# A change to a kernel

A Trainium2 kernel in Tile. Each change is traced through the code before it is run; then its result is given, and at the end why.

## The inputs

From the reference program:

~~~python
D_MODEL = 1024
BATCH = 1
SEQ = 256
DEPTH = 2
SGU_CHUNK = 128
SGU_GROUPS = 4
SGU_WIDTH = 512
SGU_GROUP_W = SGU_WIDTH // SGU_GROUPS
SSM_WIDTH = 512
SSM_GROUP = 16
SSM_GROUPS = SSM_WIDTH // SSM_GROUP
SSM_STATE = 64
DT_MIN = 0.001
DT_MAX = 0.1
ATT_HEADS = 8
HEAD_DIM = 64
ATT_WIDTH = ATT_HEADS * HEAD_DIM
MOBA_BLOCK = 256
MOBA_TOPK = 3
Q_CHUNK = 128
N_BRANCH = 3
IN_COLS = 2 * SGU_WIDTH + SSM_WIDTH + 3 * ATT_WIDTH + N_BRANCH * D_MODEL
D_FF = -(-8 * D_MODEL // (3 * 256)) * 256
DN_ALPHA = (2 * DEPTH) ** 0.25
DN_BETA = (8 * DEPTH) ** -0.25
LN_EPS = 1e-5
NEG_INF = -1e30
kernel_name = "gated_hybrid_gmlp_s5_moba_deepnorm"
~~~

The reference program's inputs, by name, type and shape:

~~~text
x: float32 [1, 256, 1024]
w_in: float32 [2, 1024, 6144]
sgu_ln_g: float32 [2, 512]
sgu_ln_b: float32 [2, 512]
sgu_w: float32 [2, 4, 128, 128]
sgu_b: float32 [2, 4, 128]
ssm_lambda_re: float32 [2, 32, 64]
ssm_lambda_im: float32 [2, 32, 64]
ssm_log_dt: float32 [2, 32]
ssm_b_re: float32 [2, 32, 64, 16]
ssm_b_im: float32 [2, 32, 64, 16]
ssm_c_re: float32 [2, 32, 16, 64]
ssm_c_im: float32 [2, 32, 16, 64]
ssm_d: float32 [2, 512]
glu_w: float32 [2, 512, 512]
glu_b: float32 [2, 512]
w_branch_a: float32 [2, 512, 1024]
w_branch_b: float32 [2, 512, 1024]
w_branch_c: float32 [2, 512, 1024]
w_out: float32 [2, 1024, 1024]
ln1_g: float32 [2, 1024]
ln1_b: float32 [2, 1024]
ffn_w1: float32 [2, 1024, 2816]
ffn_w3: float32 [2, 1024, 2816]
ffn_w2: float32 [2, 2816, 1024]
ln2_g: float32 [2, 1024]
ln2_b: float32 [2, 1024]
~~~

## The kernel

This version passes the check below. Parts that the changes do not touch are left out, as marked.

~~~python
import math
from collections import deque
from contextlib import ExitStack
import concourse.bass as bass
import concourse.tile as tile
from concourse import mybir
from concourse._compat import with_exitstack
from concourse.masks import make_identity
F32 = mybir.dt.float32
F32R = mybir.dt.float32r
I32 = mybir.dt.int32
AF = mybir.ActivationFunctionType
OP = mybir.AluOpType
AX = mybir.AxisListType
P = 128
D = 1024
S = 256
DEPTH = 2
KD = D // P
FFT = 22
ALPHA = (2 * DEPTH) ** 0.25
EPS = 1e-5
GC = 0.044715
GS = math.sqrt(2.0 / math.pi)
# ... lines 25 to 40 stand in the diff
    plan += [("in_as", 3072 + D + 512 * c, q) for c in range(2) for q in range(4)]
    plan += [("glu", m, 0) for m in range(2)]
# ... lines 43 to 59 stand in the diff
class Weights:
    def __init__(self, nc, pool, wts):
        self.nc, self.pool, self.wts = nc, pool, wts
        self.n = DEPTH * NPC
        self.raw, self.split = {}, {}
        self.nr = self.ns = self.at = 0
    def _raw(self, upto):
        while self.nr < min(upto, self.n):
            t = self.pool.tile([P, 1024], F32, tag="raw", name=f"raw{self.nr}", bufs=RAW)
            self.nc.sync.dma_start(t, self.wts[self.nr])
            self.raw[self.nr] = t
            self.nr += 1
    def _split(self, upto):
        nc = self.nc
        while self.ns < min(upto, self.n):
            i = self.ns
            self._raw(i + 1)
            t = self.raw.pop(i)
# ... lines 78 to 84 stand in the diff
            self._raw(i + 1 + LOOK_RAW)
    def get(self, what):
        assert PLAN[self.at % NPC][0] == what, (PLAN[self.at % NPC], what)
        self._split(self.at + 1 + LOOK_SP)
        r = self.split.pop(self.at)
        self.at += 1
        return r
@with_exitstack
def tile_hybrid_trunk(ctx: ExitStack, tc: tile.TileContext, x, xt, wts, prm, sbc, sgw, sgb, lng, sgl, out):
    nc = tc.nc
    V, A, G, T_ = nc.vector, nc.scalar, nc.gpsimd, nc.tensor
# ... lines 96 to 109 stand in the diff
    prs = cp.tile([P, 56 * DEPTH], F32, name="prs")
    nc.sync.dma_start(prs, prm)
    xtmp = [wp.tile([P, 1024], F32, tag="raw", name=f"xt{i}", bufs=RAW) for i in range(2)]
    for t in range(2):
        nc.sync.dma_start(xtmp[t], xt[t])
    W._raw(2)
    ident = cp.tile([P, P], F32, name="ident")
    make_identity(nc, ident)
    dist = cp.tile([P, 384], F32, name="dist")
    G.iota(dist[:, 0:128], pattern=[[-1, 128]], base=0, channel_multiplier=1, allow_small_or_imprecise_dtypes=True)
    G.iota(dist[:, 128:384], pattern=[[-1, 256]], base=128, channel_multiplier=1, allow_small_or_imprecise_dtypes=True)
    G.affine_select(dist[:, 0:128], dist[:, 0:128], pattern=[[-1, 128]], compare_op=OP.is_ge, fill=BIG,
                    base=0, channel_multiplier=1)
    G.affine_select(dist[:, 128:384], dist[:, 128:384], pattern=[[-1, 256]], compare_op=OP.is_ge, fill=BIG,
                    base=128, channel_multiplier=1)
    mhalf = cp.tile([P, 1], F32, name="mhalf")
    G.memset(mhalf, -0.5)
    def split_x(src, t, k0):
        hi = xT[:, 0, k0:k0 + 4, t * P:(t + 1) * P]
        A.activation(hi, src, AF.Copy)
        V.tensor_tensor(xT[:, 1, k0:k0 + 4, t * P:(t + 1) * P], src, hi.bitcast(F32), OP.subtract)
# ... lines 131 to 133 left out
    W._split(2)
    for t in range(2):
        nc.sync.dma_start(xres[t], x[t])
    NS = DEPTH * 16
    par = {n: cp.tile([P, NS], F32, name="par_" + n) for n in ("r", "c", "s", "cr", "ci")}
    d_half = cp.tile([P, 4 * DEPTH], F32, name="d_half")
    gb_half = cp.tile([P, 4 * DEPTH], F32, name="gb_half")
    def ssm_params():
# ... lines 142 to 144 left out
        scr = work("gq", name="scr", bufs=3)
# ... lines 146 to 152 left out
        ta, tb, tcc, td, te, dt, th, em, two, sn = (free.pop() for _ in range(10))
        ti = free.pop().bitcast(I32)
        magic = 12582912.0
        def horner(o, z, cs):
            ts(o, z, cs[0], OP.mult)
            for c in cs[1:]:
                stt(o, o, c, z, OP.add, OP.mult)
        def exp_parts(z):
            ts(ta, z, 89.0, OP.min, -104.0, OP.max)
            ts(tb, ta, 1.0 / math.log(2.0), OP.mult, magic, OP.add)
            ts(tb, tb, magic, OP.subtract)
            stt(ta, tb, -0.693359375, ta, OP.mult, OP.add)
            stt(ta, tb, 2.12194440e-4, ta, OP.mult, OP.add)
            horner(em, ta, [1.0 / math.factorial(k) for k in range(8, 0, -1)])
            ts(tb, tb, 128.0, OP.min, -127.0, OP.max)
            ts(ti, tb, 127.0, OP.add, 8388608.0, OP.mult)
            return ti.bitcast(F32)
        two = exp_parts(ldt)
        stt(dt, em, 1.0, two, OP.add, OP.mult)
# ... lines 172 to 174 left out
        stt(par["r"], em, 1.0, two, OP.add, OP.mult)
        tt(em, em, two, OP.mult)
        stt(em, two, 1.0, em, OP.subtract, OP.add)
        ts(ta, th, 0.5, OP.mult)
        ts(tb, ta, 1.0 / math.pi, OP.mult, magic, OP.add)
        ts(tb, tb, magic, OP.subtract)
        for c in (3.140625, 9.67502593994140625e-4, 1.509957990978376432e-7):
            stt(ta, tb, -c, ta, OP.mult, OP.add)
# ... lines 183 to 185 left out
        stt(sn, sn, 1.0, ta, OP.add, OP.mult)
        horner(td, tb, [(-1) ** k / f(2 * k) for k in range(8, 0, -1)])
        stt(td, td, 1.0, sn, OP.add, OP.mult)
        ts(par["s"], td, 2.0, OP.mult)
        stt(sn, sn, -2.0, sn, OP.mult, OP.mult)
        ts(par["c"], sn, 1.0, OP.add)
        tt(em, em, par["c"], OP.mult)
        tt(em, em, sn, OP.add)
# ... lines 194 to 196 left out
        tt(ta, ta, tb, OP.add)
        V.reciprocal(te, ta)
        tt(ta, em, lre, OP.mult)
        tt(tb, td, lim, OP.mult)
        tt(ta, ta, tb, OP.add)
        tt(par["cr"], ta, te, OP.mult)
        tt(ta, td, lre, OP.mult)
        tt(tb, em, lim, OP.mult)
        tt(ta, ta, tb, OP.subtract)
        tt(par["ci"], ta, te, OP.mult)
    ssm_params()
    cpad = cp.tile([P, 2, 16, 32], F32, name="cpad")
    G.memset(cpad, 0.0)
    def mm(o, l, r, start, stop):
        T_.matmul(o, l, r, start=start, stop=stop, skip_group_check=True)
    def mm3(o, wh, wl, ah, al, start, stop, w_moves):
        prods = ((wh, ah), (wh, al), (wl, ah))
# ... lines 214 to 225 stand in the diff
            h, l = pcs[q]
            for kk in range(2):
                k = 2 * q + kk
                mm3(outs[t], h[:, 512 * kk:512 * kk + 512], l[:, 512 * kk:512 * kk + 512],
                    lhs(0, k, t), lhs(1, k, t), k == 0, k == ktiles - 1, True)
        if order == "kt":
            for q in range(npc):
# ... lines 233 to 244 stand in the diff
        return xT[:, part, k, t * P:(t + 1) * P]
    def w_stationary(what, o):
        h, l = W.get(what)
        for k in range(KD):
            mm3(o, h[:, P * k:P * k + P], l[:, P * k:P * k + P], xT[:, 0, k, :], xT[:, 1, k, :],
                k == 0, k == KD - 1, False)
        tick()
    def gelu2(o, src, half=False):
        shp = list(src.shape)
        sqv = work("gq", name="gq", bufs=3)[:, :math.prod(shp[1:])]
        if len(shp) == 3:
            sqv = sqv.rearrange("p (a b) -> p a b", a=shp[1])
        A.activation(sqv, src, AF.Square, scale=math.sqrt(GC * (4 if half else 1)))
# ... lines 258 to 280 stand in the diff
            V.scalar_tensor_tensor(y[:, c], y[:, c], rs, gb[1][:, c], OP.mult, OP.add)
            if last:
# ... lines 283 to 289 stand in the diff
    def bcast(dst, src, n):
        nc.sync.dma_start(dst, bass.AP(tensor=src.tensor, offset=src.offset, ap=[[0, P], [1, n]]))
    def br_tiles(name):
        return [sp.tile([P, 4, S], F32R, tag="br" + s, name=name + s, bufs=2) for s in "hl"]
    def ssm_prep(l):
        bst = work("tg", name="bst", bufs=4).rearrange("p (c i h) -> p c i h", c=2, i=16)
        nc.sync.dma_start(bst.rearrange("p c i h -> p (c i h)"), sbc[l, 0])
        cst = work("tg", name="cst", bufs=4).rearrange("p (c i h) -> p c i h", c=2, i=16)
        nc.sync.dma_start(cst.rearrange("p c i h -> p (c i h)"), sbc[l, 1])
        bb = sp.tile([P, 2, 16, 32], F32, tag="kT", name="bb")
        G.memset(bb, 0.0)
        bq = work("gq", (P, 2, 16, 16), name="bq", bufs=3)
        lc = slice(16 * l, 16 * l + 16)
        bc = {n: par[n][:, lc].unsqueeze(2).to_broadcast([P, 16, 16]) for n in ("cr", "ci")}
        for c in range(2):
            G.tensor_tensor(bq[:, 0], bst[:, 0], bc["cr" if c == 0 else "ci"], OP.mult)
            G.tensor_tensor(bq[:, 1], bst[:, 1], bc["ci" if c == 0 else "cr"], OP.mult)
            for q in range(2):
                pr = slice(64 * q, 64 * q + 64)
                G.tensor_tensor(bb[pr, c, :, 16 * q:16 * q + 16], bq[pr, 0], bq[pr, 1],
                                OP.subtract if c == 0 else OP.add)
        tab = sp.tile([P, 16, 2, P], F32, tag="tab", name="tab")
# ... lines 312 to 314 left out
        while m < P:
            w = min(16, 256 // m)
            for i in range(0, 16, w):
                ii = slice(i, i + w)
                cm = tab[:, ii, 0:1, m - 1:m].to_broadcast([P, w, 2, m])
                sm = tab[:, ii, 1:2, m - 1:m].to_broadcast([P, w, 2, m])
                n = tab[:, ii, :, m:2 * m]
                u = sp.tile([P, 512], F32, tag="tabt", name="tabt", bufs=1)[:, :w * 2 * m]
                u = u.rearrange("p (i c t) -> p i c t", i=w, c=2)
                E = V if l == 0 and (i // w) % 2 == 0 else G
                E.tensor_tensor(u, tab[:, ii, :, 0:m], sm, OP.mult)
                E.tensor_tensor(n, tab[:, ii, :, 0:m], cm, OP.mult)
                E.tensor_tensor(n[:, :, 0], n[:, :, 0], u[:, :, 1], OP.subtract)
                E.tensor_tensor(n[:, :, 1], n[:, :, 1], u[:, :, 0], OP.add)
            m *= 2
        for c in range(2):
            for q in range(2):
                G.tensor_scalar(cpad[64 * q:64 * q + 64, c, :, 16 * q:16 * q + 16], cst[64 * q:64 * q + 64, c],
                                0.5 if c == 0 else -0.5, None, OP.mult)
# ... lines 334 to 340 stand in the diff
                V.tensor_tensor(bt[1][:, c], b, bt[0][:, c].bitcast(F32), OP.subtract)
# ... lines 342 to 347 stand in the diff
        sg_b = work("tg", name="sg_b", bufs=4)
        bcast(sg_g, sgl[l, 0], 512)
        bcast(sg_b, sgl[l, 1], 512)
        wtr = sp.tile([P, 4, P], F32, tag="wtr", name="wtr")
        nc.sync.dma_start(wtr, sgw[l])
        G.affine_select(wtr, wtr, pattern=[[0, 4], [1, P]], compare_op=OP.is_ge, fill=0.0,
# ... lines 354 to 380 stand in the diff
            cs = [tab[:, i, c, :].unsqueeze(1).unsqueeze(1).to_broadcast([P, 2, 2, P]) for c in range(2)]
            a1 = work("sa", (P, 2, 2, P))
            a2 = work("sb", (P, 2, 2, P))
            v = work("sv", (P, 2, 2, P))
            b = b.rearrange("p c (h s) -> p c h s", h=2)
            V.tensor_tensor(a1, b, cs[0], OP.mult)
            V.tensor_tensor(a2, b, cs[1], OP.mult)
            G.tensor_tensor(v[:, 0], a1[:, 0], a2[:, 1], OP.add)
            G.tensor_tensor(v[:, 1], a1[:, 1], a2[:, 0], OP.subtract)
            ss[i] = (cs, v)
        def ssm_scan(i):
            cs, v = ss[i]
            g = work("sg", (P, 2, 2, P), bufs=1)
            rb = par["r"][:, 16 * l + i:16 * l + i + 1].to_broadcast([P, P])
            for c in range(2):
                V.tensor_tensor_scan(g[:, c, 0], rb, v[:, c, 0], 0.0, OP.mult, OP.add)
            ini = sp.tile([P, 2, 2], F32, tag="ini", name="ini", bufs=2)
            e = g[:, :, 0, P - 1]
            V.tensor_scalar(ini[:, 0], e, tab[:, i, 1, P - 1:P], None, OP.mult)
            V.scalar_tensor_tensor(ini[:, 1, 0:1], e[:, 0:1], tab[:, i, 0, P - 1:P], ini[:, 0, 1:2], OP.mult, OP.subtract)
            V.scalar_tensor_tensor(ini[:, 1, 1:2], e[:, 1:2], tab[:, i, 0, P - 1:P], ini[:, 0, 0:1], OP.mult, OP.add)
            for c in range(2):
                V.tensor_tensor_scan(g[:, c, 1], rb, v[:, c, 1], ini[:, 1, c:c + 1], OP.mult, OP.add)
            a1 = work("sa", (P, 2, 2, P))
            a2 = work("sb", (P, 2, 2, P))
            h = work("sv", (P, 2, 2, P))
            V.tensor_tensor(a1, g, cs[0], OP.mult)
            V.tensor_tensor(a2, g, cs[1], OP.mult)
            G.tensor_tensor(h[:, 0], a1[:, 0], a2[:, 1], OP.subtract)
            G.tensor_tensor(h[:, 1], a1[:, 1], a2[:, 0], OP.add)
            ss[i] = h
        ys = {}
        def ssm_y(i):
# ... lines 414 to 420 stand in the diff
                          tile_position=(0, 32 * r))
            if r == 3:
                xh = work("gx", (P, S), bufs=1)
                dd = d_half[:, 4 * l + j:4 * l + j + 1]
# ... lines 425 to 446 stand in the diff
        brc = br_tiles("brc")
        at, atp = {}, {}
# ... lines 449 to 455 stand in the diff
            V.scalar_tensor_tensor(sc, dist, -(2.0 ** -(h + 1)), b[:, 0:384], OP.mult, OP.add)
            st = sp.tile([P, 3, 2], F32, tag="ast", name="ast", bufs=2)
            seg = [sc[:, 0:128], sc[:, 128:384]]
            for i in range(2):
                V.tensor_reduce(st[:, 0, i:i + 1], seg[i], AX.X, OP.max, negate=True)
            for i in range(2):
                A.activation(seg[i], seg[i], AF.Exp, bias=st[:, 0, i:i + 1], accum_out=st[:, 1, i:i + 1])
            V.reciprocal(st[:, 2], st[:, 1])
            for i in range(2):
                G.tensor_scalar(seg[i], seg[i], st[:, 2, i:i + 1], None, OP.mult)
            at[h] = sc
# ... lines 467 to 479 stand in the diff
            T_.matmul(po[:, 0:256], vt[0][:, hc], pt[:, 0:256], start=True, stop=False, skip_group_check=True,
                      tile_position=tp)
            T_.matmul(po[:, 128:256], vt[1][:, hc], pt[:, 256:384], start=False, stop=True, skip_group_check=True,
                      tile_position=tp)
# ... lines 484 to 538 stand in the diff
                A.activation(g, pg[t], AF.Tanh, scale=0.5)
                tg.append(g)
            return tg
        def merge(t, c, tg, ps, first):
            cc = slice(512 * c, 512 * c + 512)
            if first:
                V.scalar_tensor_tensor(merged[t][:, cc], tg, 1.0, ps, OP.add, OP.mult)
            else:
                V.scalar_tensor_tensor(tg, tg, 1.0, ps, OP.add, OP.mult)
# ... lines 548 to 571 stand in the diff
                    mm3(b[:, m, :], h_[:, c0:c0 + P], l_[:, c0:c0 + P], zt[0][:, k, :], zt[1][:, k, :],
                        k == 0, k == 3, False)
            t = work("gq", (P, 2, S), name="gl", bufs=3)
            for m in range(2):
                mi = 2 * m2 + m
                A.activation(t[:, m], b[:, m], AF.Tanh, scale=0.5, bias=gb_half[:, 4 * l + mi:4 * l + mi + 1])
            mc = slice(2 * m2, 2 * m2 + 2)
# ... lines 579 to 621 stand in the diff
        for i in range(2):
            bcast(gb2[i], lng[l, 1, i], D)
        def swi(o, p1, p3):
            t = work("sa", name="swt")
            V_in = t.rearrange("p (a b) -> p a b", a=p1.shape[1]) if len(p1.shape) == 3 else t
            A.activation(V_in, p1, AF.Tanh, scale=0.5)
            V.scalar_tensor_tensor(V_in, V_in, 1.0, p1, OP.add, OP.mult)
            V.tensor_tensor(o, V_in, p3, OP.mult)
        hT = {}
# ... lines 631 to 639 stand in the diff
            hh = work("sb", name="hh")
# ... lines 641 to 668 stand in the diff
            if i % 2 == 0:
                hc = br_tiles("hc")
            hh = work("sb", (P, 2, S), name="hh2")
            swi(hh, pp[0], pp[1])
            s = slice(2 * (i % 2), 2 * (i % 2) + 2)
            A.activation(hc[0][:, s, :], hh, AF.Copy, scale=0.5)
# ... lines 675 to 695 stand in the diff
    a = {k: np.asarray(v) for k, v in inp.items()}
    f = np.float32
    r = {}
    x = a["x"][0]
    r["x"] = np.ascontiguousarray(x.reshape(2, P, D))
    r["xt"] = np.ascontiguousarray(x.reshape(2, P, KD, P).transpose(0, 3, 2, 1).reshape(2, P, D))
    wts = np.empty((DEPTH * NPC, P, 1024), f)
    n = 0
    def act_st(w, c, q):
        return w[256 * q:256 * q + 256, c:c + 512].reshape(2, P, 512).transpose(1, 0, 2).reshape(P, 1024)
    def w_st(w, c):
        return w[:, c:c + P].reshape(-1, P, P).transpose(1, 0, 2).reshape(P, -1)
    for l in range(DEPTH):
        for what, c, q in PLAN:
            if what == "in_as":
                v = act_st(a["w_in"][l], c, q)
            elif what == "in_ws":
                v = w_st(a["w_in"][l], c)
            elif what in ("bra", "brb", "brc"):
                v = act_st(a["w_branch_" + what[2]][l], c, q)
            elif what == "glu":
                v = np.concatenate([w_st(a["glu_w"][l], P * (2 * c + m)) for m in range(2)], 1)
            elif what == "out":
                v = act_st(a["w_out"][l], c, q)
            elif what in ("w1as", "w3as"):
                v = act_st(a["ffn_" + what[:2]][l], c, q)
            elif what in ("w1", "w3"):
                v = w_st(a["ffn_" + what][l], P * c)
# ... lines 724 to 728 left out
    def states(z):
        return z.reshape(DEPTH, 16, P).transpose(2, 0, 1).reshape(P, DEPTH * 16)
    def chans(z):
        return z.reshape(DEPTH, 4, P).transpose(2, 0, 1).reshape(P, DEPTH * 4)
# ... lines 733 to 735 left out
    b = np.stack([a["ssm_b_re"], a["ssm_b_im"]], 1).reshape(DEPTH, 2, 16, P, 16).transpose(0, 3, 1, 2, 4)
    c = np.stack([a["ssm_c_re"], a["ssm_c_im"]], 1).reshape(DEPTH, 2, 16, 2, 16, 64)
    c = c.transpose(0, 3, 5, 1, 2, 4).reshape(DEPTH, P, 2, 16, 16)
    r["sbc"] = np.ascontiguousarray(np.stack([b, c], 1).reshape(DEPTH, 2, P, 512))
    r["sgw"] = np.ascontiguousarray(a["sgu_w"].transpose(0, 3, 1, 2))
    r["sgb"] = np.ascontiguousarray(a["sgu_b"].reshape(DEPTH, 512))
# ... lines 742 to 745 left out
def kernel(**inputs):
# ... lines 747 to 753 left out
    for name in _ARGS:
        v = data[name]
        arrays[f"in_{name}_dram"] = v
        args.append(nc.dram_tensor(f"in_{name}_dram", v.shape, _mybir.dt.from_np(v.dtype), kind="ExternalInput").ap())
    args.append(nc.dram_tensor("out_0_dram", (S, D), _mybir.dt.float32, kind="ExternalOutput").ap())
# ... lines 759 to 761 left out
    return r.results[0]["out_0_dram"].reshape(1, S, D)
~~~

## The check

Each version is built for the chip and then run in the instruction-level simulator with its race detector on. The run must end, and the outputs must be finite and agree with the reference within bounds. A version can fail by a data race, a semaphore race, a deadlock, NaN or inf, wrong values, a read of memory that it has not written, or a refusal by the build. The simulator fills memory that was never written with NaN and refuses most reads of bytes that still belong to an earlier tile. Tile gives a tile its slot at its first write; tiles of one tag take their slots in the order in which the code first writes them, while other ready work may be reordered; a deadlock over slots is found when the kernel is built.

## Change 1, to the kernel above

~~~diff
--- before.py
+++ after.py
@@ -25,16 +25,23 @@
 BIG = 2.56e32
 RAW, NSP = 4, 6
 LOOK_RAW, LOOK_SP = 4, 2
-POOL_LO = 0
+SSM_AT, SSM_STEP = 8, 2.7
+ATT_AT, ATT_STEP, ATT_LAG = 24, 1.7, 1.5
+ON_POOL = (2, 3, 72, 73)
+MANUAL = True
+W2_STEP = (3, 2, 2, 2, 2, 2, 2, 2, 1)
+def on_pool(i):
+    i %= NPC
+    return i in ON_POOL or 8 <= i < 56 and i % 3 == 2
 def piece_plan():
     plan = []
     plan += [("in_as", 2560, q) for q in range(4)]
     plan += [("in_ws", 1024 + P * m, 0) for m in range(4)]
+    plan += [("in_as", 512, q) for q in range(4)]
+    plan += [("in_ws", P * m, 0) for m in range(4)]
     plan += [("in_ws", 2048 + P * m, 0) for m in range(4)]
     plan += [("in_ws", 1536 + P * m, 0) for m in range(4)]
-    plan += [("in_as", 512, q) for q in range(4)]
-    plan += [("in_ws", P * m, 0) for m in range(4)]
-    for b in (2, 0):
+    for b in (0, 2):
         for c in range(2):
             plan += [("in_as", 3072 + b * D + 512 * c, q) for q in range(4)]
             plan += [("br" + "abc"[b], 512 * c, q) for q in range(2)]
@@ -43,17 +50,13 @@
     plan += [("brb", 512 * c, q) for c in range(2) for q in range(2)]
     plan += [("out", 512 * c, q) for c in range(2) for q in range(4)]
     plan += [("w1as", 0, q) for q in range(4)] + [("w3as", 0, q) for q in range(4)]
-    w2next = 0
+    done = 0
     for i in range(9):
         m = 4 + 2 * i
         plan += [("w1", m, 0), ("w1", m + 1, 0), ("w3", m, 0), ("w3", m + 1, 0)]
-        if i == 0:
-            plan += [("w2", kk, 0) for kk in range(4)]
-            w2next = 4
-        else:
-            plan += [("w2", kk, 0) for kk in range(w2next, w2next + 2)]
-            w2next += 2
-    plan += [("w2", kk, 0) for kk in range(w2next, FFT)]
+        plan += [("w2", kk, 0) for kk in range(done, done + W2_STEP[i])]
+        done += W2_STEP[i]
+    plan += [("w2", kk, 0) for kk in range(done, FFT)]
     return plan
 PLAN = piece_plan()
 NPC = len(PLAN)
@@ -78,7 +81,7 @@
             hi = self.pool.tile([P, 1024], F32R, tag="whi", name=f"whi{i}", bufs=NSP)
             lo = self.pool.tile([P, 1024], F32R, tag="wlo", name=f"wlo{i}", bufs=NSP)
             nc.scalar.activation(hi, t, AF.Copy)
-            eng = nc.gpsimd if POOL_LO and i % POOL_LO == POOL_LO - 1 else nc.vector
+            eng = nc.gpsimd if on_pool(i) else nc.vector
             eng.tensor_tensor(lo, t, hi.bitcast(F32), OP.subtract)
             self.split[i] = (hi, lo)
             self.ns += 1
@@ -96,14 +99,18 @@
     cp = ctx.enter_context(tc.tile_pool(name="cp", bufs=1))
     wp = ctx.enter_context(tc.tile_pool(name="wp", bufs=1))
     sp = ctx.enter_context(tc.tile_pool(name="sp", bufs=1))
-    ps_acc = ctx.enter_context(tc.tile_pool(name="psacc", bufs=4, space=bass.MemoryType.PSUM))
-    ps_mm = ctx.enter_context(tc.tile_pool(name="psmm", bufs=4, space=bass.MemoryType.PSUM))
+    psum = ctx.enter_context(tc.tile_pool(name="pp", bufs=1, space=bass.MemoryType.PSUM))
     def work(tag, shape=(P, 512), name=None, bufs=2):
         return sp.tile(list(shape), F32, tag=tag, name=name or tag, bufs=bufs)
-    def acc(name):
-        return ps_acc.tile([P, 512], F32, tag="acc", name=name)
-    def mmb(name):
-        return ps_mm.tile([P, 512], F32, tag="mm", name=name)
+    if MANUAL:
+        ctx.enter_context(tc.manual_schedule())
+    turn = {}
+    def bank(group, name):
+        n = turn.get(group, 0)
+        turn[group] = n + 1
+        return psum.tile([P, 512], F32, tag=f"b{group[n % len(group)]}", name=name)
+    AS, WS, SD, PY, ACC = (0, 1, 2), (3, 4), (5, 6), (7,), (0, 1, 2, 7)
+    FF, XT, PV = (3, 4, 5, 6), (3, 4), (4,)
     W = Weights(nc, wp, wts)
     xT = cp.tile([P, 2, KD, S], F32R, name="xT")
     xres = [cp.tile([P, D], F32, name=f"xres{t}") for t in range(2)]
@@ -214,12 +221,15 @@
         for n, (w, a) in enumerate(prods):
             l, r = (a, w) if w_moves else (w, a)
             mm(o, l, r, start and n == 0, stop and n == 2)
-    side = deque()
-    def tick(n=1):
-        for _ in range(n):
-            if side:
-                side.popleft()()
-    def act_stationary(what, lhs, ktiles, outs, order="kt", ticks=1):
+    side = []
+    def at_piece(n, f):
+        side.append((n, len(side), f))
+        side.sort(key=lambda e: e[:2])
+    def tick():
+        n = W.at % NPC or NPC
+        while side and side[0][0] <= n:
+            side.pop(0)[2]()
+    def act_stationary(what, lhs, ktiles, outs, order="kt", mid=None):
         npc = ktiles // 2
         pcs = []
         def go(q, t):
@@ -233,12 +243,14 @@
                 pcs.append(W.get(what))
                 go(q, 0)
                 go(q, 1)
-                tick(ticks)
+                tick()
         else:
             for q in range(npc):
                 pcs.append(W.get(what))
                 go(q, 0)
-                tick(ticks)
+                tick()
+            if mid:
+                mid()
             for q in range(npc):
                 go(q, 1)
     def x_lhs(part, k, t):
@@ -258,23 +270,24 @@
         V.scalar_tensor_tensor(sqv, sqv, 1.0, src, OP.add, OP.mult)
         A.activation(sqv, sqv, AF.Tanh, scale=GS * (2 if half else 1))
         V.scalar_tensor_tensor(o, sqv, 1.0, src, OP.add, OP.mult)
-    def rstd_of(y, n, eps, name):
-        st = sp.tile([P, 2, 6], F32, tag="bst", name="bst", bufs=2)
-        for i in range(n // 512):
-            V.bn_stats(st[:, i, :], y[:, 512 * i:512 * i + 512])
+    def rstd_of(st, eps):
         mv = sp.tile([P, 2], F32, tag="mv", name="mv", bufs=2)
-        V.bn_aggr(mv, st[:, :n // 512, :])
+        V.bn_aggr(mv, st)
         ve = sp.tile([P, 1], F32, tag="ve", name="ve", bufs=2)
         G.tensor_scalar(ve, mv[:, 1:2], eps, None, OP.add)
         rs = sp.tile([P, 1], F32, tag="rs", name="rs", bufs=2)
         G.tensor_tensor(rs, ve, mhalf, OP.pow)
         return mv[:, 0:1], rs
-    def layer_norm(t, pss, gb, last):
+    lns = {}
+    def ln_half(t, h, ps):
+        c = slice(512 * h, 512 * h + 512)
+        if h == 0:
+            lns[t] = sp.tile([P, 2, 6], F32, tag="bst", name="bst", bufs=2)
+        V.scalar_tensor_tensor(xres[t][:, c], xres[t][:, c], ALPHA, ps, OP.mult, OP.add)
+        V.bn_stats(lns[t][:, h, :], xres[t][:, c])
+    def ln_fin(t, gb, last):
         y = xres[t]
-        for h in range(2):
-            c = slice(512 * h, 512 * h + 512)
-            V.scalar_tensor_tensor(y[:, c], y[:, c], ALPHA, pss[h], OP.mult, OP.add)
-        mu, rs = rstd_of(y, D, EPS, "ln")
+        mu, rs = rstd_of(lns.pop(t), EPS)
         for h in range(2):
             c = slice(512 * h, 512 * h + 512)
             V.scalar_tensor_tensor(y[:, c], y[:, c], mu, gb[0][:, c], OP.subtract, OP.mult)
@@ -283,7 +296,7 @@
                 nc.sync.dma_start(out[t * P:(t + 1) * P, c], y[:, c])
     def x_transpose(t):
         for h in range(2):
-            b = mmb("xtp").rearrange("p (k s) -> p k s", k=4)
+            b = bank(XT, "xtp").rearrange("p (k s) -> p k s", k=4)
             for k in range(4):
                 T_.transpose(b[:, k, :], xres[t][:, 512 * h + P * k:512 * h + P * k + P], ident)
             split_x(b, t, 4 * h)
@@ -334,7 +347,7 @@
         def b_transpose():
             bt = [cp.tile([P, 2, 4, P], F32R, tag="bt" + s, name="bt" + s) for s in "hl"]
             for c in range(2):
-                b = mmb("btp").rearrange("p (j s) -> p j s", j=4)
+                b = bank(WS, "btp").rearrange("p (j s) -> p j s", j=4)
                 for j in range(4):
                     T_.transpose(b[:, j, :], bb[:, c, 4 * j:4 * j + 4, :].rearrange("p i h -> p (i h)"), ident)
                 A.activation(bt[0][:, c], b, AF.Copy)
@@ -342,6 +355,7 @@
             return bt
         return b_transpose, tab
     prep = ssm_prep(0)
+    late = None
     for l in range(DEPTH):
         b_transpose, tab = prep
         sg_g = work("tg", name="sg_g", bufs=4)
@@ -354,27 +368,27 @@
                         base=0, channel_multiplier=-1)
         sgbt = sp.tile([P, 4, P], F32, tag="sgbt", name="sgbt")
         bcast(sgbt.rearrange("p g t -> p (g t)"), sgb[l], 512)
-        pv = [acc(f"pv{t}") for t in range(2)]
-        act_stationary("in_as", x_lhs, KD, pv, order="tk")
+        pv = [bank(AS, f"pv{t}") for t in range(2)]
+        act_stationary("in_as", x_lhs, KD, pv, order="tk", mid=late)
         vt = [sp.tile([P, 512], F32, tag=f"vt{t}", name=f"vt{t}") for t in range(2)]
         for t in range(2):
             A.activation(vt[t], pv[t], AF.Copy)
         uT = [sp.tile([P, 4, S], F32R, tag="uT" + s, name="uT" + s) for s in "hl"]
         for m2 in range(2):
-            b = mmb("pu").rearrange("p (m s) -> p m s", m=2)
+            b = bank(WS, "pu").rearrange("p (m s) -> p m s", m=2)
             for m in range(2):
                 w_stationary("in_ws", b[:, m, :])
             uh = uT[0][:, 2 * m2:2 * m2 + 2, :]
             A.activation(uh, b, AF.Copy)
             V.tensor_tensor(uT[1][:, 2 * m2:2 * m2 + 2, :], b, uh.bitcast(F32), OP.subtract)
         bt = b_transpose()
-        zt = br_tiles("z")
+        zt = []
         zf = sp.tile([P, 4, S], F32, tag="zf", name="zf")
         ss = {}
         def ssm_bu(i):
             j, r = divmod(i, 4)
             rr = slice(32 * r, 32 * r + 32)
-            b = mmb("pbu").rearrange("p (c s) -> p c s", c=2)
+            b = bank(SD, "pbu").rearrange("p (c s) -> p c s", c=2)
             for c in range(2):
                 mm3(b[:, c, :], bt[0][rr, c, j, :], bt[1][rr, c, j, :], uT[0][rr, j, :], uT[1][rr, j, :],
                     True, True, False)
@@ -414,7 +428,7 @@
             j, r = divmod(i, 4)
             h = ss.pop(i)
             if r == 0:
-                ys[j] = mmb("py")
+                ys[j] = bank(PY, "py")
             o = ys[j][32 * r:32 * r + 32, 0:S]
             for c in range(2):
                 T_.matmul(o, cpad[:, c, i, :], h[:, c].rearrange("p h s -> p (h s)"), start=c == 0, stop=c == 1, skip_group_check=True,
@@ -425,22 +439,53 @@
                 V.scalar_tensor_tensor(xh, uT[0][:, j, :].bitcast(F32), dd, ys[j][:, 0:S], OP.mult, OP.add)
                 V.scalar_tensor_tensor(xh, uT[1][:, j, :].bitcast(F32), dd, xh, OP.mult, OP.add)
                 gelu2(zf[:, j, :], xh, half=True)
-                A.activation(zt[0][:, j, :], zf[:, j, :], AF.Copy)
-                V.tensor_tensor(zt[1][:, j, :], zf[:, j, :], zt[0][:, j, :].bitcast(F32), OP.subtract)
-        for i in range(19):
-            if i < 16:
-                side.append(lambda i=i: ssm_bu(i))
-            def rest(i=i):
-                if 1 <= i <= 16:
-                    ssm_scan(i - 1)
-                if i >= 3:
-                    ssm_y(i - 3)
-            side.append(rest)
+        def z_split(j):
+            if not zt:
+                zt.extend(br_tiles("z"))
+            A.activation(zt[0][:, j, :], zf[:, j, :], AF.Copy)
+            V.tensor_tensor(zt[1][:, j, :], zf[:, j, :], zt[0][:, j, :].bitcast(F32), OP.subtract)
+        for i in range(16):
+            at_piece(SSM_AT + SSM_STEP * i, lambda i=i: ssm_bu(i))
+            at_piece(SSM_AT + SSM_STEP * (i + 0.5), lambda i=i: ssm_scan(i))
+            at_piece(SSM_AT + SSM_STEP * (i + 1.2), lambda i=i: ssm_y(i))
+        for j in range(4):
+            at_piece(max(37 + j, SSM_AT + SSM_STEP * (4 * j + 4.2)), lambda j=j: z_split(j))
+        psv = [bank(AS, f"psv{t}") for t in range(2)]
+        act_stationary("in_as", x_lhs, KD, psv)
+        vv = sp.tile([P, 2, 512], F32, tag="mrg", name="vv", bufs=2)
+        for t in range(2):
+            y = vv[:, t, :]
+            gelu2(y, psv[t])
+            st = sp.tile([P, 2, 6], F32, tag="bst", name="bst", bufs=2)
+            V.bn_stats(st[:, 0, :], y)
+            mu, rs = rstd_of(st[:, 0:1, :], 4 * EPS)
+            V.scalar_tensor_tensor(y, y, mu, sg_g, OP.subtract, OP.mult)
+            V.scalar_tensor_tensor(y, y, rs, sg_b, OP.mult, OP.add)
+        uu = sp.tile([P, 4, S], F32, tag="mrg", name="uu", bufs=2)
+        for m2 in range(2):
+            b = bank(WS, "psu").rearrange("p (m s) -> p m s", m=2)
+            for m in range(2):
+                w_stationary("in_ws", b[:, m, :])
+            gelu2(uu[:, 2 * m2:2 * m2 + 2, :], b)
+        bra = br_tiles("bra")
+        def sgu_mix(t):
+            b = bank(SD, "pmx").rearrange("p (g t) -> p g t", g=4)
+            for g in range(4):
+                T_.matmul(b[:, g, :], vv[:, t, P * g:P * g + P], wtr[:, g, :], start=True, stop=True,
+                          skip_group_check=True)
+            tm = work("gq", (P, 4, P), name="sgm", bufs=3)
+            V.tensor_tensor(tm, b, sgbt, OP.add)
+            tcs = slice(t * P, t * P + P)
+            V.scalar_tensor_tensor(tm, uu[:, :, tcs], 0.5, tm, OP.mult, OP.mult)
+            A.activation(bra[0][:, :, tcs], tm, AF.Copy)
+            V.tensor_tensor(bra[1][:, :, tcs], tm, bra[0][:, :, tcs].bitcast(F32), OP.subtract)
+        at_piece(20, lambda: sgu_mix(0))
+        at_piece(22, lambda: sgu_mix(1))
         kT = sp.tile([P, 4, S], F32, tag="kT", name="kT")
         qT = sp.tile([P, 4, S], F32, tag="qT", name="qT")
         for dst, sc in ((kT, 1.0), (qT, 0.125)):
             for m2 in range(2):
-                b = mmb("pkq").rearrange("p (m s) -> p m s", m=2)
+                b = bank(WS, "pkq").rearrange("p (m s) -> p m s", m=2)
                 for m in range(2):
                     w_stationary("in_ws", b[:, m, :])
                 A.activation(dst[:, 2 * m2:2 * m2 + 2, :], b, AF.Copy, scale=sc)
@@ -449,7 +494,7 @@
         def att_s(h):
             m, o = divmod(h, 2)
             rr = slice(64 * o, 64 * o + 64)
-            b = mmb("pss")
+            b = bank(SD, "pss")
             T_.matmul(b[:, 0:128], qT[rr, m, 0:P], kT[rr, m, 0:P], start=True, stop=True, skip_group_check=True)
             T_.matmul(b[:, 128:384], qT[rr, m, P:S], kT[rr, m, :], start=True, stop=True, skip_group_check=True)
             sc = work("as", (P, 384))
@@ -467,13 +512,13 @@
         def att_v(h):
             m, o = divmod(h, 2)
             sc = at.pop(h)
-            b = mmb("ppt")
+            b = bank(SD, "ppt")
             for i in range(3):
                 T_.transpose(b[:, P * i:P * i + P], sc[:, P * i:P * i + P], ident)
             pt = work("at", (P, 384), bufs=1)
             A.activation(pt, b[:, 0:384], AF.Copy)
             if o == 0:
-                atp[m] = mmb("ppv")
+                atp[m] = bank(PV, "ppv")
             po = atp[m][64 * o:64 * o + 64]
             hc = slice(64 * h, 64 * h + 64)
             tp = (0, 64 * o)
@@ -484,55 +529,13 @@
             if o == 1:
                 A.activation(brc[0][:, m, :], atp[m][:, 0:S], AF.Copy)
                 V.tensor_tensor(brc[1][:, m, :], atp[m][:, 0:S], brc[0][:, m, :].bitcast(F32), OP.subtract)
-        side2 = []
-        for h in range(9):
-            def f(h=h):
-                if h < 8:
-                    att_s(h)
-                if h >= 1:
-                    att_v(h - 1)
-            side2.append(f)
-        old = list(side)
-        side.clear()
-        while old or side2:
-            if old:
-                side.append(old.pop(0))
-            if side2:
-                side.append(side2.pop(0))
-        psv = [acc(f"psv{t}") for t in range(2)]
-        act_stationary("in_as", x_lhs, KD, psv, ticks=2)
-        vv = sp.tile([P, 2, 512], F32, tag="mrg", name="vv", bufs=2)
-        for t in range(2):
-            y = vv[:, t, :]
-            gelu2(y, psv[t])
-            mu, rs = rstd_of(y, 512, 4 * EPS, "sg")
-            V.scalar_tensor_tensor(y, y, mu, sg_g, OP.subtract, OP.mult)
-            V.scalar_tensor_tensor(y, y, rs, sg_b, OP.mult, OP.add)
-        uu = sp.tile([P, 4, S], F32, tag="mrg", name="uu", bufs=2)
-        for m2 in range(2):
-            b = mmb("psu").rearrange("p (m s) -> p m s", m=2)
-            for m in range(2):
-                w_stationary("in_ws", b[:, m, :])
-                tick()
-            gelu2(uu[:, 2 * m2:2 * m2 + 2, :], b)
-        bra = br_tiles("bra")
-        def sgu_mix(t):
-            b = mmb("pmx").rearrange("p (g t) -> p g t", g=4)
-            for g in range(4):
-                T_.matmul(b[:, g, :], vv[:, t, P * g:P * g + P], wtr[:, g, :], start=True, stop=True,
-                          skip_group_check=True)
-            tm = work("gq", (P, 4, P), name="sgm", bufs=3)
-            V.tensor_tensor(tm, b, sgbt, OP.add)
-            tcs = slice(t * P, t * P + P)
-            V.scalar_tensor_tensor(tm, uu[:, :, tcs], 0.5, tm, OP.mult, OP.mult)
-            A.activation(bra[0][:, :, tcs], tm, AF.Copy)
-            V.tensor_tensor(bra[1][:, :, tcs], tm, bra[0][:, :, tcs].bitcast(F32), OP.subtract)
-        for t in range(2):
-            side.insert(2 + 4 * t, lambda t=t: sgu_mix(t))
-        merged = [None, None]
+        for h in range(8):
+            at_piece(ATT_AT + ATT_STEP * h, lambda h=h: att_s(h))
+            at_piece(ATT_AT + ATT_STEP * h + ATT_LAG, lambda h=h: att_v(h))
+        merged = [sp.tile([P, D], F32, tag="mrg", name=f"mg{t}", bufs=2) for t in range(2)]
         def gates(c):
-            pg = [acc(f"pg{t}") for t in range(2)]
-            act_stationary("in_as", x_lhs, KD, pg, ticks=1)
+            pg = [bank(AS, f"pg{t}") for t in range(2)]
+            act_stationary("in_as", x_lhs, KD, pg)
             tg = []
             for t in range(2):
                 g = work("tg", name=f"tg{t}", bufs=4)
@@ -548,24 +551,19 @@
                 G.tensor_tensor(merged[t][:, cc], merged[t][:, cc], tg, OP.add)
         def br_lhs(br):
             return lambda part, k, t: br[part][:, k, t * P:(t + 1) * P]
-        for n, (b, br) in enumerate((("c", brc), ("a", bra))):
+        for n, (b, br) in enumerate((("a", bra), ("c", brc))):
             for c in range(2):
                 tg = gates(c)
-                pb = [acc(f"pb{t}") for t in range(2)]
-                if n == 0 and c == 0:
-                    while side and len(side) > 0 and any_att(side):
-                        tick()
-                    merged = [sp.tile([P, D], F32, tag="mrg", name=f"mg{t}", bufs=2) for t in range(2)]
-                act_stationary("br" + b, br_lhs(br), 4, pb, ticks=1)
+                pb = [bank(AS, f"pb{t}") for t in range(2)]
+                act_stationary("br" + b, br_lhs(br), 4, pb)
                 for t in range(2):
                     merge(t, c, tg[t], pb[t], n == 0)
         tgb = [gates(c) for c in range(2)]
-        while side:
-            tick()
+        assert not side
         brb = br_tiles("brb")
         for m2 in range(2):
             h_, l_ = W.get("glu")
-            b = mmb("pglu").rearrange("p (m s) -> p m s", m=2)
+            b = bank(WS, "pglu").rearrange("p (m s) -> p m s", m=2)
             for m in range(2):
                 for k in range(4):
                     c0 = (4 * m + k) * P
@@ -579,43 +577,44 @@
             V.scalar_tensor_tensor(t, t, 1.0, zf[:, mc, :], OP.add, OP.mult)
             A.activation(brb[0][:, mc, :], t, AF.Copy, scale=0.5)
             V.scalar_tensor_tensor(brb[1][:, mc, :], t, 0.5, brb[0][:, mc, :].bitcast(F32), OP.mult, OP.subtract)
-        pcs = []
-        pb = {}
-        for t in range(2):
-            for c in range(2):
-                pb[t, c] = acc(f"pbb{t}{c}")
-                for q in range(2):
-                    if t == 0:
-                        pcs.append(W.get("brb"))
-                    h_, l_ = pcs[2 * c + q]
-                    for kk in range(2):
-                        k = 2 * q + kk
-                        cs = slice(512 * kk, 512 * kk + 512)
-                        mm3(pb[t, c], h_[:, cs], l_[:, cs], brb[0][:, k, t * P:(t + 1) * P],
-                            brb[1][:, k, t * P:(t + 1) * P], k == 0, k == 3, True)
-                merge(t, c, tgb[c][t], pb[t, c], False)
         def m_transpose(t, h):
-            b = mmb("mtp").rearrange("p (k s) -> p k s", k=4)
+            b = bank(WS, "mtp").rearrange("p (k s) -> p k s", k=4)
             for k in range(4):
                 T_.transpose(b[:, k, :], merged[t][:, 512 * h + P * k:512 * h + P * k + P], ident)
             ks, tcs = slice(4 * h, 4 * h + 4), slice(t * P, t * P + P)
             A.activation(xT[:, 0, ks, tcs], b, AF.Copy, scale=0.5)
             V.scalar_tensor_tensor(xT[:, 1, ks, tcs], b, 0.5, xT[:, 0, ks, tcs].bitcast(F32), OP.mult, OP.subtract)
-        for t in range(2):
-            for h in range(2):
-                m_transpose(t, h)
+        pcs = []
+        def branch_b(t, c):
+            o = bank(AS, f"pbb{t}{c}")
+            for q in range(2):
+                if t == 0:
+                    pcs.append(W.get("brb"))
+                h_, l_ = pcs[2 * c + q]
+                for kk in range(2):
+                    k = 2 * q + kk
+                    cs = slice(512 * kk, 512 * kk + 512)
+                    mm3(o, h_[:, cs], l_[:, cs], brb[0][:, k, t * P:(t + 1) * P],
+                        brb[1][:, k, t * P:(t + 1) * P], k == 0, k == 3, True)
+            merge(t, c, tgb[c][t], o, False)
+        branch_b(0, 0)
+        branch_b(0, 1)
+        branch_b(1, 0)
+        m_transpose(0, 0)
+        branch_b(1, 1)
+        m_transpose(0, 1)
         gb1 = [sp.tile([P, D], F32, tag="mrg", name=f"ln1{i}", bufs=2) for i in range(2)]
         for i in range(2):
             bcast(gb1[i], lng[l, 0, i], D)
-        po = {}
         for c in range(2):
-            o2 = [acc(f"po{t}{c}") for t in range(2)]
-            act_stationary("out", x_lhs, KD, o2, order="tk")
+            o2 = [bank(AS, f"po{t}{c}") for t in range(2)]
+            act_stationary("out", x_lhs, KD, o2, order="tk",
+                           mid=(lambda: (m_transpose(1, 0), m_transpose(1, 1))) if c == 0 else None)
             for t in range(2):
-                po[t, c] = o2[t]
+                ln_half(t, c, o2[t])
         for t in range(2):
-            layer_norm(t, [po[t, 0], po[t, 1]], gb1, False)
-            x_transpose(t)
+            ln_fin(t, gb1, False)
+        x_transpose(0)
         if l + 1 < DEPTH:
             prep = ssm_prep(l + 1)
         gb2 = [sp.tile([P, D], F32, tag="mrg", name=f"ln2{i}", bufs=2) for i in range(2)]
@@ -631,9 +630,9 @@
         h0 = br_tiles("h0")
         for i in range(4):
             hT[i] = (h0, i)
-        p1 = [mmb(f"p1{t}") for t in range(2)]
-        act_stationary("w1as", x_lhs, KD, p1, order="tk")
-        p3 = [mmb(f"p3{t}") for t in range(2)]
+        p1 = [bank(FF, f"p1{t}") for t in range(2)]
+        act_stationary("w1as", x_lhs, KD, p1, order="tk", mid=lambda: x_transpose(1))
+        p3 = [bank(FF, f"p3{t}") for t in range(2)]
         act_stationary("w3as", x_lhs, KD, p3, order="tk")
         hs = []
         for t in range(2):
@@ -641,28 +640,28 @@
             swi(hh, p1[t], p3[t])
             hs.append(hh)
         for t in range(2):
-            b = mmb("htp").rearrange("p (k s) -> p k s", k=4)
+            b = bank(XT, "htp").rearrange("p (k s) -> p k s", k=4)
             for k in range(4):
                 T_.transpose(b[:, k, :], hs[t][:, P * k:P * k + P], ident)
             tcs = slice(t * P, t * P + P)
             A.activation(h0[0][:, :, tcs], b, AF.Copy, scale=0.5)
             V.scalar_tensor_tensor(h0[1][:, :, tcs], b, 0.5, h0[0][:, :, tcs].bitcast(F32), OP.mult, OP.subtract)
-        a2 = {(t, c): acc(f"f{t}{c}") for t in range(2) for c in range(2)}
-        def w2_tok(kk, t, pc):
+        a2 = {(t, c): bank(ACC, f"f{t}{c}") for t in range(2) for c in range(2)}
+        def w2_part(kk, t, c, pc):
             tiles, i = hT[kk]
-            for c in range(2):
-                cs = slice(512 * c, 512 * c + 512)
-                mm3(a2[t, c], pc[0][:, cs], pc[1][:, cs], tiles[0][:, i, t * P:(t + 1) * P],
-                    tiles[1][:, i, t * P:(t + 1) * P], kk == 0, kk == FFT - 1, True)
+            cs = slice(512 * c, 512 * c + 512)
+            mm3(a2[t, c], pc[0][:, cs], pc[1][:, cs], tiles[0][:, i, t * P:(t + 1) * P],
+                tiles[1][:, i, t * P:(t + 1) * P], kk == 0, kk == FFT - 1, True)
         def w2_piece(kk):
             pc = W.get("w2")
             for t in range(2):
-                w2_tok(kk, t, pc)
+                for c in range(2):
+                    w2_part(kk, t, c, pc)
         done = 0
         for i in range(9):
             pp = []
             for w in ("w1", "w3"):
-                b = mmb("p" + w).rearrange("p (m s) -> p m s", m=2)
+                b = bank(FF, "p" + w).rearrange("p (m s) -> p m s", m=2)
                 for m in range(2):
                     w_stationary(w, b[:, m, :])
                 pp.append(b)
@@ -675,21 +674,21 @@
             V.scalar_tensor_tensor(hc[1][:, s, :], hh, 0.5, hc[0][:, s, :].bitcast(F32), OP.mult, OP.subtract)
             for k in range(2):
                 hT[4 + 2 * i + k] = (hc, 2 * (i % 2) + k)
-            for _ in range(4 if i == 0 else 2):
+            for _ in range(W2_STEP[i]):
                 w2_piece(done)
                 done += 1
         last = []
-        for kk in range(done, FFT):
-            last.append(W.get("w2"))
-            w2_tok(kk, 0, last[-1])
-        for kk in range(done, FFT):
-            w2_tok(kk, 1, last[kk - done])
         for t in range(2):
-            layer_norm(t, [a2[t, 0], a2[t, 1]], gb2, l == DEPTH - 1)
-            if l < DEPTH - 1:
-                x_transpose(t)
-def any_att(side):
-    return True
+            for c in range(2):
+                for n, kk in enumerate(range(done, FFT)):
+                    if t == c == 0:
+                        last.append(W.get("w2"))
+                    w2_part(kk, t, c, last[n])
+                ln_half(t, c, a2[t, c])
+            ln_fin(t, gb2, l == DEPTH - 1)
+        if l < DEPTH - 1:
+            x_transpose(0)
+            late = lambda: x_transpose(1)
 _ARGS = ["x", "xt", "wts", "prm", "sbc", "sgw", "sgb", "lng", "sgl"]
 def layout(inp):
     import numpy as np
~~~

### Trace

1. Hunks in diff order.
- Constants and `on_pool`: which pieces take the low-part subtract on the Pool engine. `piece_plan`: new order of pieces, w2 pieces dealt by `W2_STEP`.
- `_split`: engine choice for `lo` (tags `raw`, `whi`, `wlo`).
- Pools: `ps_acc` and `ps_mm` become one PSUM pool with `bufs=1` and tags `b0`..`b7`, chosen by `bank(group, name)`; `manual_schedule` is entered.
- `side`, `at_piece`, `tick`: side work keyed to piece numbers; `act_stationary` gains `mid`.
- `rstd_of`, `ln_half`, `ln_fin`: the layer norm is cut in halves (tag `bst`).
- `x_transpose`, `b_transpose`, pv, pu, SSM, SGU and attention blocks: moved to banks and to piece times; `z_split` is new (tag `br`).
- `merged`, gates, branch order a then c, `branch_b`, m_transpose in `mid`, `gb1` (tag `mrg`).
- FFN: p1, p3, htp, `a2`, `w2_part`, `W2_STEP`, the tail, and `late`.

2. Plan against consumption. Per layer the pieces number: value 1-4, u 5-8, sgu v 9-12, sgu u 13-16, k 17-20, q 21-24, branch a 25-36, branch c 37-48, gates b 49-56, glu 57-58, brb 59-62, out 63-70, w1as 71-74, w3as 75-78. The body calls `W.get` in this order. `W2_STEP` sums to 18, so 4 of the 22 w2 pieces remain, and the tail gets them at t == c == 0. The assert in `get` holds.

3. Does side work fire before its data? `ssm_bu(0)` at 8 is queued after piece 8, so it fires at tick 9, with `uT` and `bt` already written. A middle one, `ssm_bu(7)`, is at 26.9 and fires at 27. The last, `ssm_y(15)`, is at 8 + 2.7*16.2 = 51.74 and fires at 52, so `assert not side` after piece 56 holds. `z_split(3)` comes at 51.74 too, with a later sequence number than `ssm_y(15)`, so `zf[:, 3, :]` is written first. `sgu_mix` at 20 and 22 follows vv (after 12) and uu (after 16). `att_s(0)` fires inside tick 24, before the last qT copy, but it reads m = 0, copied after piece 22. `att_v(7)` at 37.4 fires at 38, ahead of the brc pieces at 41. These close.

4. Tag `br`, two slots each: bra is written from 20 and read to 36; brc is written from 26 and read to 48; z starts at `max(37, 8 + 2.7*4.2 = 19.34)` = 37, after bra's last matmul at 36. brb follows glu's start, when brc is finished. No cycle in this tag.

5. Tag `raw`, four slots: split i frees one and then loading reaches i+4, leaving four outstanding. Tags `whi` and `wlo`, six slots: a token-last call holds four pieces, and the fourth `get` splits two beyond, exactly six. The next split needs the first piece's second-half matmuls (`go(q, 1)`), which the code emits before it. This closes only if those matmuls can run; that matters in step 8.

6. Tag `mrg`, two slots: `gb1[1]` is loaded after `m_transpose(0, 1)`, but `merged[1]` is still to be read by `m_transpose(1, 0)` and `m_transpose(1, 1)` in the `mid` of out c=0. Is that a cycle? The load would wait on the sync queue. After the last brb `get` (at = 61), splits reach index 63 and raw loads index 67. The out c=0 pieces are indices 62-65, and their gets split up to 67, all loaded ahead of the blocked DMA. So PE can reach the transposes without it. Whether `manual_schedule` tolerates this order is not printed; it stays a possible fault only.

7. PSUM, the early part. AS: pv in b0,b1; psv in b2,b0; pg in b1,b2; pb in b0,b1; each is read before its bank comes round. PY: one bank, and ys[j] ends at r == 3 before the next j begins. PV is b4: ppv opens at tick 26, after the pkq copies (piece 24), and ends at 38, before pglu at 57. SD users open and close inside one closure. The out call with mtp touches b3,b4 while po sits in AS. No overlap so far.

8. PSUM, the FFN start. `FF, XT, PV = (3, 4, 5, 6), (3, 4), (4,)`. The call is `p1 = [bank(FF, f"p1{t}") for t in range(2)]`, then `act_stationary("w1as", x_lhs, KD, p1, order="tk", mid=lambda: x_transpose(1))`. In layer 0 the FF counter is 0, so p1[0] carries tag b3 and p1[1] b4. `WS` and `XT` are equal tuples and therefore share a counter; every use adds an even number per block, so xtp h=0 takes b3 and h=1 takes b4. Even an odd count would still use both banks.

Order of first writes on b3: p1[0] is first written by `go(0, 0)` on piece 71. After piece 74's `go(3, 0)`, `mid` runs and `x_transpose(1)` makes its first transpose into a new b3 tile. Each tag has `bufs=1`, so that tile needs p1[0] released.

Who reads p1[0] last? `swi(hh, p1[t], p3[t])`, printed after the whole w3as call. So the transpose waits on a read that the code emits later.

Could other work let that read go first? The swi of t=0 reads p1[0] first in its Tanh, which `manual_schedule` keeps in written order on ACT, behind `split_x`'s copy of the xtp tile and behind the splits of the w3as pieces. The w1as pieces 71-74 are held by `go(q, 1)`, which reads `xT[..., P:S]`, the very bytes `x_transpose(1)` writes through `split_x`. With six `whi` slots and four held, only two w3as pieces can be split; the third needs piece 71's slot. That needs `go(0, 1)`, which needs xT for t=1, which needs xtp, which needs p1[0]'s bank. The ring closes even if PE work were reordered, as long as ACT keeps its written order, and in program order it closes at once.

9. The same pattern elsewhere. The `late` call uses XT while pv sits in b0,b1, so it does not meet the trap. htp uses b3,b4 after both swi calls, when p1 is released. `a2` takes b0,b1,b2,b7, away from the FF banks 3-6, and ln_half reads each at the end. In the tail `w2_part` holds its four pieces with nothing further needed from slots. These are sound.

10. Operands: Pool's new subtract in `on_pool` reads `raw` and `whi`, both in SBUF; the Trainium skill says in its PSUM page that GpSimd cannot touch PSUM, and none is touched there.

11. Ranking. The `gb1[1]` load in step 6 is only possible trouble. The b3 ring in step 8 arises in layer 0, through one-slot tag `b3` and the written order that `manual_schedule` keeps on ACT. A cycle over slots is found when the kernel is built, before any value is computed. The forecast is a deadlock at `x_transpose(1)` inside the w1as call.

Verdict before the run: it deadlocks (chance of passing: 4 in 100).

### Result

The version deadlocked.

~~~text
DeadlockException: Deadlock detected!
Tile xtp_2924 (needed by I-2925, InstMatmult from kernel.py::301) is waiting for a slot of tag 'b3' of pool 'pp' (bufs=1); all of that tag's slots are held by p10_2874.
Tile raw80_2968 (needed by I-2969, InstDMACopy from kernel.py::72) is waiting for a slot of tag 'raw' of pool 'wp' (bufs=4); all of that tag's slots are held by raw76_2880, raw77_2892, raw78_2904, raw79_2916.
If the tiles on a line above must be live at the same time, raise bufs= for their tag or give some of them another tag.
  line 758, in kernel: with _tile.TileContext(nc) as tc:
~~~

## Trying a fix

Step 8 found this: the message's xtp_2924 wants b3, held by p10_2874, which is p1[0]. The raw80 line only follows from the stalled splits. XT can take banks outside FF; as the counter stands, (5, 6) would meet p1 in layer 1, where FF starts at count 22.

~~~diff
--- before.py
+++ after.py
@@ -111,5 +111,5 @@
         return psum.tile([P, 512], F32, tag=f"b{group[n % len(group)]}", name=name)
     AS, WS, SD, PY, ACC = (0, 1, 2), (3, 4), (5, 6), (7,), (0, 1, 2, 7)
-    FF, XT, PV = (3, 4, 5, 6), (3, 4), (4,)
+    FF, XT, PV = (3, 4, 5, 6), (1, 7), (4,)
     W = Weights(nc, wp, wts)
     xT = cp.tile([P, 2, KD, S], F32R, name="xT")
~~~

Banks 1 and 7 are clear of p1 and p3 in both layers. The po tiles are read before x_transpose(0), and htp ends before a2 opens. AS takes 32 turns per layer, so in the late call pv sits on b2 and b0. The count of banks stays at eight. The gb1[1] load lies ahead of raw80 on the sync queue and did not appear in the message. A fault later in layer 1 could still be hidden. Chance of passing: 85 in 100.

The patched version passed the check.

The run confirms that moving `XT` off the `FF` banks cures the ring, which stood in layer 0 alone, since in layer 1 p1 sits on b5 and b6; the patched version was not run on a chip. It adds no order beyond what bank reuse asks and gives up no part of the change: `x_transpose(1)` stays in `mid`. Banks 1 and 7 are now shared with AS, PY and ACC, so they rest on those tiles being read first. No other place needs mending.

## Why change 1 failed

A slot passes on only after its holder's last reader, which follows from the code and the message; a callback must therefore not need a slot whose holder has a reader that cannot run until the callback has run. Before the change both `x_transpose(t)` calls followed `layer_norm` and stood ahead of the w1as call, so their tiles did not wait for a reader of p1.

On a chip. The build stops while the instructions are being ordered, so no program exists and nothing reaches a chip.

The trace in hindsight. The forecast was right. Step 8 decided it, and its slot count fits raw76 to raw79.

Step 3, "`att_s(0)` fires inside tick 24": it is registered after piece 24's tick, so it fires at tick 25. Step 4, "brc is written from 26": `att_v(0)` writes no brc; `att_v(1)`, at 27.2, writes first at tick 28. Step 9, "pv sits in b0,b1": `late` acts only in layer 1, where the AS counter starts at 32, so pv sits in b2 and b0. None of these alters the finding.

The second doubt, `gb1[1]` on `mrg`, stands unchanged in the patched version, whose pass settles it for the check.

To carry over. When a callback that opens a one-slot PSUM tile is inserted inside a matmul call, check that no reader of the tile that holds its bank has to wait for the callback, and recount rotating bank counters in the second layer too.
